# A change to a kernel

A Trainium2 kernel in Tile. Each change is traced through the code before it is run; then its result is given, and at the end why.

## The inputs

From the reference program:

~~~python
D_MODEL = 1024
BATCH = 1
SEQ = 2048
DEPTH = 2
N_MIXERS = 2
EPS = 1e-6
GLA_HEADS = 4
GLA_DK = D_MODEL // 2
GLA_DV = D_MODEL
GLA_HEAD_DK = GLA_DK // GLA_HEADS
GLA_HEAD_DV = GLA_DV // GLA_HEADS
GLA_GATE_RANK = 16
GLA_GATE_TAU = 16.0
GLA_CHUNK = 64
GLA_IN = 2 * GLA_DK + 2 * GLA_DV + GLA_GATE_RANK
CONV_E = D_MODEL
CONV_K = 31
CONV_IN = 3 * CONV_E
N_GLA_LAYERS = (DEPTH + 1) // 2
N_CONV_LAYERS = DEPTH // 2
kernel_name = 'hybrid_gla_conformer_gated'
_drawn_inputs = setup_inputs
def setup_inputs(seed: int = 0) -> dict:
    key = jax.random.key(seed)
    ks = jax.random.split(key, 16)
    f32 = jnp.float32
    nrm = lambda k, shape, s: jax.random.normal(k, shape, f32) * s
    return {
        'x': nrm(ks[0], (BATCH, SEQ, D_MODEL), 1.0),
        'norm_w': 1.0 + nrm(ks[1], (DEPTH, D_MODEL), 0.02),
        'final_norm_w': 1.0 + nrm(ks[2], (D_MODEL,), 0.02),
        'gla_w_in': nrm(ks[3], (N_GLA_LAYERS, D_MODEL, GLA_IN), D_MODEL ** -0.5),
        'gla_w_g2': nrm(ks[4], (N_GLA_LAYERS, GLA_GATE_RANK, GLA_DK), GLA_GATE_RANK ** -0.5),
        'gla_b_g': nrm(ks[5], (N_GLA_LAYERS, GLA_DK), 0.02),
        'gla_gn_w': 1.0 + nrm(ks[6], (N_GLA_LAYERS, GLA_DV), 0.02),
        'gla_w_out': nrm(ks[7], (N_GLA_LAYERS, GLA_DV, D_MODEL), GLA_DV ** -0.5),
        'conv_w_in': nrm(ks[8], (N_CONV_LAYERS, D_MODEL, CONV_IN), D_MODEL ** -0.5),
        'conv_dw_w': nrm(ks[9], (N_CONV_LAYERS, CONV_K, CONV_E), CONV_K ** -0.5),
        'conv_dw_b': nrm(ks[10], (N_CONV_LAYERS, CONV_E), 0.02),
        'conv_ln_w': 1.0 + nrm(ks[11], (N_CONV_LAYERS, CONV_E), 0.02),
        'conv_ln_b': nrm(ks[12], (N_CONV_LAYERS, CONV_E), 0.02),
        'conv_w_out': nrm(ks[13], (N_CONV_LAYERS, CONV_E, D_MODEL), CONV_E ** -0.5),
    }
def setup_inputs(seed=0):
    import zlib
    import numpy as np
    out = dict(_drawn_inputs(seed))
    spreads = {}
    factors = {'final_norm_w': 2.785,
     'gla_b_g': 8.0,
     'gla_gn_w': 5.079,
     'conv_dw_b': 5.21,
     'conv_ln_w': 8.0,
     'conv_ln_b': 8.0}
    for name, (base, spread) in spreads.items():
        noise = np.random.default_rng([zlib.crc32(name.encode()), seed]).standard_normal(out[name].shape)
        drawn = base * np.exp(spread * noise) if base else spread * noise
        out[name] = __import__('jax').numpy.asarray(drawn.astype(out[name].dtype))
    for name, factor in factors.items():
        out[name] = (out[name] * factor).astype(out[name].dtype)
    return out
~~~

## The kernel

This version passes the check below.

~~~python
from contextlib import ExitStack
import concourse.bass as bass
import concourse.tile as tile
from concourse import mybir
from concourse._compat import with_exitstack
F32 = mybir.dt.float32
F32R = mybir.dt.float32r
I32 = mybir.dt.int32
AF = mybir.ActivationFunctionType
ALU = mybir.AluOpType
P = 128
D = 1024
T = 2048
TH = 1024
NB = 512
KT = D // P
HEADS = 4
CK = 64
EPS = 1e-6
TAU = 16.0
DK = 128
DV = 256
TAPS = 31
HALO = 15
SIDE = 4
PRIO = 100
C_NW1, C_NW2, C_FW, C_BG, C_GN, C_DWB, C_LNW, C_LNB, C_DWE, C_DWO = (
    0, 8, 16, 24, 28, 36, 44, 52, 60, 188)
C_COLS = 308
@with_exitstack
def kernel_body(
    ctx: ExitStack,
    tc: tile.TileContext,
    xT: bass.AP,
    wall: bass.AP,
    wg: bass.AP,
    wg2: bass.AP,
    cst: bass.AP,
    ident_d: bass.AP,
    masks_d: bass.AP,
    out: bass.AP,
):
    nc = tc.nc
    act, dve, pool, pe, sp = nc.scalar, nc.vector, nc.gpsimd, nc.tensor, nc.sync
    x1d = tc.dram_tile((D, T), F32, name="x1_scratch")
    gd = tc.dram_tile((2, D, TH), F32, name="g_scratch")
    szd = tc.dram_tile((2, D, TH), F32, name="sz_scratch")
    yd = tc.dram_tile((D, TH), F32, name="y_scratch")
    const = ctx.enter_context(tc.tile_pool(name="const", bufs=1))
    actp = ctx.enter_context(tc.tile_pool(name="actp", bufs=16))
    wp = ctx.enter_context(tc.tile_pool(name="wp", bufs=2))
    small = ctx.enter_context(tc.tile_pool(name="small", bufs=4))
    ps_mm = ctx.enter_context(tc.tile_pool(name="ps_mm", bufs=3, space=bass.MemoryType.PSUM))
    ps_b = ctx.enter_context(tc.tile_pool(name="ps_b", bufs=2, space=bass.MemoryType.PSUM))
    ps_m = ctx.enter_context(tc.tile_pool(name="ps_m", bufs=3, space=bass.MemoryType.PSUM))
    def mm_bank():
        return ps_mm.tile([P, NB], F32, name="mm")
    def b_bank():
        return ps_b.tile([P, NB], F32, name="pb")
    def m_bank():
        return ps_m.tile([P, NB], F32, name="pm")
    def cc(base, j, n=1):
        return C[:, base + j:base + j + n]
    C = const.tile([P, C_COLS], F32, name="C")
    sp.dma_start(out=C, in_=cst)
    ident = const.tile([P, P], F32, name="ident")
    ones = const.tile([P, P], F32, name="ones")
    pool.memset(ones, 1.0)
    mhalf = const.tile([P, 8], F32, name="mhalf")
    pool.memset(mhalf, -0.5)
    rt = const.tile([P, 16], F32, name="rt")
    r2 = const.tile([P, 16], F32, name="r2")
    e2 = const.tile([P, 16], F32, name="e2")
    halo = const.tile([P, KT, 2, HALO], F32, name="halo")
    pool.memset(halo, 0.0)
    bcar = const.tile([P, KT], F32, name="bcar")
    pool.tensor_copy(bcar, cc(C_DWB, 0, 8))
    dwb2 = const.tile([P, KT], F32, name="dwb2")
    dwc = const.tile([P, KT, 16], F32, name="dwc")
    U = [("u", j) for j in range(8)]
    Z = [("z", j) for j in range(4)]
    SCHED = [U[:3] + Z[:1] + U[3:5] + Z[1:2] + U[5:7] + Z[2:3] + U[7:] + Z[3:]] * 2
    order = list(range(0, 16)) * 2
    for sched in SCHED:
        order += [16 + j if s == "u" else 24 + j for s, j in sched]
    order += list(range(28, 32)) * 4
    wstate = {"next": 0, "ready": []}
    def load_unit():
        i = wstate["next"]
        if i >= len(order):
            return
        wstate["next"] = i + 1
        u = order[i]
        wh = wp.tile([P, KT, 256], F32R, name="wh")
        wl = wp.tile([P, KT, 256], F32R, name="wl")
        for s in range(2):
            ks = slice(4 * s, 4 * s + 4)
            raw = wp.tile([P, 4, 256], F32, name="wr")
            sp.dma_start(out=raw, in_=wall[u].rearrange("p (k c) -> p k c", c=256)[:, ks, :])
            act.activation(wh[:, ks, :], raw, AF.Copy)
            pool.tensor_tensor(wl[:, ks, :], raw, wh[:, ks, :].bitcast(F32), ALU.subtract)
        wstate["ready"].append((u, wh, wl))
    def next_unit(expect):
        with tc.high_priority(offset=PRIO):
            while len(wstate["ready"]) < 2 and wstate["next"] < len(order):
                load_unit()
        u, wh, wl = wstate["ready"].pop(0)
        assert u == expect, (u, expect)
        return wh, wl
    def mm3(ps, terms):
        n = len(terms)
        i = 0
        for sh, sl, mh, ml in terms:
            for s, m in ((sh, mh), (sh, ml), (sl, mh)):
                pe.matmul(ps, s, m, start=(i == 0), stop=(i == 3 * n - 1))
                i += 1
    def proj_f(ps, w, c0, a):
        wh, wl = w
        mm3(ps, [(wh[:, k, c0:c0 + P], wl[:, k, c0:c0 + P], a[k][0], a[k][1]) for k in range(KT)])
    def proj_t(ps, w, a, j):
        wh, wl = w
        s = slice(j * P, (j + 1) * P)
        mm3(ps, [(a[k][0][:, s], a[k][1][:, s], wh[:, k, :], wl[:, k, :]) for k in range(KT)])
    def act_pair():
        return (actp.tile([P, NB], F32R, name="ah"), actp.tile([P, NB], F32R, name="al"))
    def inv_rms(acc, v4, r4, scale=1.0 / D):
        ps = m_bank()
        for j in range(4):
            pe.matmul(ps[:, j:j + 1], acc[:, j * P:(j + 1) * P], ones[:, 0:1], start=True, stop=True)
        dve.tensor_scalar(v4, ps[:, 0:4], scale, EPS, ALU.mult, ALU.add)
        pool.tensor_tensor(r4, v4, mhalf[:, 0:4], ALU.pow)
    def broadcast(r4, pl, tag):
        dg = pl.tile([P, NB], F32, name=tag, **({"bufs": 4} if tag == "b2" else {}))
        dve.tensor_tensor(
            dg.rearrange("p (a b) -> p a b", b=P), ident[:, None, :].to_broadcast([P, 4, P]),
            r4[:, :, None].to_broadcast([P, 4, P]), ALU.mult)
        ps = m_bank()
        pe.matmul(ps, ones, dg, start=True, stop=True)
        return ps
    def factor(q, pl, tag, dst):
        ps = broadcast(rt[:, q:q + 4], pl, tag)
        act.activation(dst, ps, AF.Copy)
        return dst
    def split(src):
        hi, lo = act_pair()
        act.activation(hi, src, AF.Copy)
        dve.tensor_tensor(lo, src, hi.bitcast(F32), ALU.subtract)
        return hi, lo
    def prep_x1(hf, rbs, temp):
        a = [[], []]
        for b in range(2):
            t0 = hf * TH + b * NB
            for k in range(KT):
                xr = temp()
                sp.dma_start(out=xr, in_=x1d[k * P:(k + 1) * P, t0:t0 + NB])
                dve.scalar_tensor_tensor(xr, xr, cc(C_NW2, k), rbs[b], ALU.mult, ALU.mult)
                a[b].append(split(xr))
        return a
    def accumulate(acc, sq, first):
        if not first:
            pool.tensor_tensor(acc, acc, sq, ALU.add)
    l1 = ExitStack()
    s2 = l1.enter_context(tc.tile_pool(name="s2", bufs=22))
    l1p = l1.enter_context(tc.tile_pool(name="l1p", bufs=1))
    l1c = l1.enter_context(tc.tile_pool(name="l1c", bufs=1))
    def t2():
        return s2.tile([P, NB], F32, name="t2")
    S = [l1c.tile([P, DV], F32, name=f"S{h}") for h in range(HEADS)]
    wgs = l1c.tile([P, KT, P], F32R, name="wgs")
    g2t = l1c.tile([96, HEADS * DK], F32R, name="g2t")
    wgr = l1c.tile([P, KT, 16], F32, name="wgr")
    g2r = l1c.tile([96, HEADS * DK], F32, name="g2r")
    masks = l1c.tile([P, 192], I32, name="masks")
    scanm = l1c.tile([P, NB], F32, name="scanm")
    pool.memset(scanm, 1.0)
    pool.memset(scanm.rearrange("p (a c) -> p a c", c=CK)[:, :, 0:1], 0.0)
    sT = [l1c.tile([P, P], F32, name=f"sT{i}") for i in range(3)]
    for t in sT:
        pool.memset(t, 0.0)
    def load_small():
        sp.dma_start(out=wgr, in_=wg)
        wgv = wgs.rearrange("p k (r s j) -> p k r s j", r=4, s=2)
        for r in range(4):
            act.activation(wgv[:, :, r, 0, :], wgr, AF.Copy)
        for r in range(4):
            dve.tensor_tensor(wgv[:, :, r, 1, :], wgr, wgv[:, :, r, 0, :].bitcast(F32), ALU.subtract)
    def load_small2():
        sp.dma_start(out=ident, in_=ident_d)
        sp.dma_start(out=g2r, in_=wg2)
        sp.dma_start(out=masks, in_=masks_d)
        act.activation(g2t, g2r, AF.Copy)
        dve.tensor_tensor(g2t[64:96], g2r[64:96], g2t[64:96].bitcast(F32), ALU.subtract)
        pool.tensor_tensor(dwb2, cc(C_DWB, 0, 8), cc(C_DWB, 0, 8), ALU.add)
        dwe = cc(C_DWE, 0, 128).rearrange("p (k m) -> p k m", m=16)
        dwo = cc(C_DWO, 0, 120).rearrange("p (k m) -> p k m", m=15)
        pool.tensor_tensor(dwc[:, :, 1:16], dwe[:, :, 1:16], dwo, ALU.add)
        pool.tensor_copy(dwc[:, :, 0:1], dwe[:, :, 0:1])
    def prep_x(hf):
        a, acc = [[], []], []
        for b in range(2):
            t0 = hf * TH + b * NB
            sa = l1p.tile([P, NB], F32, name="acc", bufs=2)
            for k in range(KT):
                hi, lo = act_pair()
                raw = t2()
                sp.dma_start(out=raw, in_=xT[k * P:(k + 1) * P, t0:t0 + NB])
                sq = sa if k == 0 else t2()
                act.activation(hi, raw, AF.Copy, scale=cc(C_NW1, k))
                act.activation(sq, raw, AF.Square)
                accumulate(sa, sq, k == 0)
                dve.scalar_tensor_tensor(lo, raw, cc(C_NW1, k), hi.bitcast(F32), ALU.mult, ALU.subtract)
                a[b].append((hi, lo))
            acc.append(sa)
        return a, acc
    def gate_low(hf, a, acc):
        g3s = []
        for b in range(2):
            q = hf * 8 + b * 4
            v4, r4 = small.tile([P, 4], F32, name="v4"), rt[:, q:q + 4]
            inv_rms(acc[b], v4, r4)
            pool.tensor_tensor(r2[:, q:q + 4], r4, r4, ALU.mult)
            dve.tensor_scalar(e2[:, q:q + 4], v4, EPS * DK, None, ALU.mult)
            rb = broadcast(r4, s2, "t2")
            rbs = t2()
            act.activation(rbs[0:96], rb[0:96], AF.Copy)
            ps = mm_bank()
            n = 0
            for k in range(KT):
                for m in a[b][k]:
                    pe.matmul(ps, wgs[:, k, :], m, start=(n == 0), stop=(n == 15))
                    n += 1
            gv = t2()
            dve.tensor_tensor(gv[0:96], ps[0:96], rbs[0:96], ALU.mult)
            g3 = l1p.tile([96, NB], F32R, name="g3", bufs=2)
            act.activation(g3, gv[0:96], AF.Copy)
            dve.tensor_tensor(g3[32:64], gv[32:64], g3[32:64].bitcast(F32), ALU.subtract)
            g3s.append(g3)
        return g3s
    def gate(h, g3):
        ps = m_bank()
        pe.matmul(ps, g2t[:, h * DK:(h + 1) * DK], g3, start=True, stop=True)
        ab, mn, bb, E = t2(), t2(), t2(), t2()
        act.activation(ab, ps, AF.Abs, bias=cc(C_BG, h))
        dve.tensor_scalar(mn, ps, cc(C_BG, h), 0.0, ALU.add, ALU.min)
        act.activation(ab, ab, AF.Exp, scale=-1.0)
        act.activation(ab, ab, AF.Ln, bias=1.0)
        pool.tensor_tensor(mn, mn, ab, ALU.subtract)
        dve.tensor_tensor_scan(bb, scanm, mn, 0.0, ALU.mult, ALU.add)
        act.activation(E, bb, AF.Exp, scale=1.0 / TAU)
        act.activation(bb, bb, AF.Exp, scale=-1.0 / TAU)
        return E, bb
    def qk(h, w, a_b, EE):
        E, Ei = EE
        Ev = E.rearrange("p (i s c) -> p i s c", s=2, c=CK)
        q_ps = mm_bank()
        proj_f(q_ps, w, 0, a_b)
        Q = l1p.tile([P, 4, 3, CK], F32, name="Q", bufs=3)
        dve.tensor_tensor(Q[:, :, 0:3:2, :], q_ps.rearrange("p (i s c) -> p i s c", s=2, c=CK), Ev, ALU.mult)
        dve.tensor_tensor(
            Q[:, :, 1, :], Q[:, :, 2, :], Ev[:, :, 0, CK - 1:CK].to_broadcast([P, 4, CK]), ALU.mult)
        k_ps = mm_bank()
        proj_f(k_ps, w, P, a_b)
        ki, kd = t2(), t2()
        dve.tensor_tensor(ki, k_ps, Ei, ALU.mult)
        kiv = ki.rearrange("p (i s c) -> p i s c", s=2, c=CK)
        kdv = kd.rearrange("p (i s c) -> p i s c", s=2, c=CK)
        eA = Ev[:, :, 0, CK - 1:CK].to_broadcast([P, 4, CK])
        eB = Ev[:, :, 1, CK - 1:CK].to_broadcast([P, 4, CK])
        pool.tensor_tensor(kdv[:, :, 0, :], kiv[:, :, 0, :], eA, ALU.mult)
        pool.tensor_tensor(kdv[:, :, 0, :], kdv[:, :, 0, :], eB, ALU.mult)
        pool.tensor_tensor(kdv[:, :, 1, :], kiv[:, :, 1, :], eB, ALU.mult)
        dec = l1p.tile([P, 4], F32, name="dec", bufs=4)
        pool.tensor_tensor(dec, Ev[:, :, 0, CK - 1], Ev[:, :, 1, CK - 1], ALU.mult)
        kt_ps = m_bank()
        for j in range(4):
            pe.transpose(kt_ps[:, j * P:(j + 1) * P], kd[:, j * P:(j + 1) * P], ident)
        kT = t2()
        act.activation(kT, kt_ps, AF.Copy)
        return Q, ki, kT, dec
    cnt = [0]
    late = []
    def run_late(n):
        while len(late) > n:
            late.pop(0)()
    def core(hf, h, i, v, sz, qkb, sink):
        Q, ki, kT, dec = qkb
        j = i % 4
        js = slice(j * P, (j + 1) * P)
        first = hf == 0 and i == 0
        st = sT[cnt[0] % 3]
        cnt[0] += 1
        def scores():
            s_ps = m_bank()
            pe.matmul(s_ps[:, 0:192], ki[:, js], Q[:, j].rearrange("p s c -> p (s c)"), start=True, stop=True)
            dve.copy_predicated(st[0:CK, :], masks[0:CK, 0:P], s_ps[0:CK, 0:P])
            dve.copy_predicated(st[CK:P, CK:P], masks[CK:P, P:P + CK], s_ps[CK:P, P:P + CK])
        def mix():
            o_ps = b_bank()[:, 0:DV]
            if not first:
                pe.matmul(o_ps, Q[:, j, 0:2].rearrange("p s c -> p (s c)"), S[h], start=True, stop=False)
            pe.matmul(o_ps, st, v, start=first, stop=True)
            if not (hf == 1 and i == 7):
                kv = b_bank()[:, 0:DV]
                pe.matmul(kv, kT[:, js], v, start=True, stop=True)
                if first:
                    dve.tensor_copy(S[h], kv)
                else:
                    dve.scalar_tensor_tensor(S[h], S[h], dec[:, j:j + 1], kv, ALU.mult, ALU.add)
            g = l1p.tile([P, DV], F32, name="g", bufs=3)
            ss = small.tile([P, 1], F32, name="ss")
            act.activation(g, o_ps, AF.Square, scale=1.0 / 16.0, accum_out=ss)
            pool.tensor_tensor(ss, ss, e2[:, hf * 8 + i:hf * 8 + i + 1], ALU.add)
            pool.tensor_tensor(ss, ss, mhalf[:, 0:1], ALU.pow)
            dve.scalar_tensor_tensor(g, o_ps, ss, sz, ALU.mult, ALU.mult)
            sink["g", i] = g
        def turn():
            g = sink.pop(("g", i))
            if i % 2 == 0:
                sink["t"] = m_bank()
            gt = sink["t"]
            for c in range(2):
                o = c * 256 + (i % 2) * P
                pe.transpose(gt[:, o:o + P], g[:, c * P:(c + 1) * P], ident)
            if i % 2 == 1:
                st = t2()
                for c in range(2):
                    cs = slice(c * 256, (c + 1) * 256)
                    act.activation(st[:, cs], gt[:, cs], AF.Copy, scale=cc(C_GN, 2 * h + c))
                if h < HEADS - 1:
                    for c in range(2):
                        r0 = (2 * h + c) * P
                        sp.dma_start(
                            out=gd[hf, r0:r0 + P, (i - 1) * P:(i + 1) * P],
                            in_=st[:, c * 256:(c + 1) * 256])
                else:
                    sink["stage"].append(st)
        return scores, mix, turn
    def head(hf, h, a, EEs, g3s, stage):
        base = 3 * h
        w = next_unit(base)
        qkb = []
        for b in range(2):
            run_late(1 if b == 0 else 0)
            qkb.append(qk(h, w, a[b], EEs[b]))
        run_late(0)
        w = next_unit(base + 1)
        vs = []
        nxt = []
        for i in range(8):
            ps = mm_bank()[:, 0:DV]
            proj_t(ps, w, a[i // 4], i % 4)
            v = l1p.tile([P, DV], F32, name="v", bufs=10)
            act.activation(v, ps, AF.Copy, scale=r2[:, hf * 8 + i:hf * 8 + i + 1])
            vs.append(v)
            if h < HEADS - 1 and i in (1, 3):
                nxt.append(gate(h + 1, g3s[i // 2]))
        w = next_unit(base + 2)
        sink = {"stage": stage}
        todo = []
        for i in range(8):
            ps = mm_bank()[:, 0:DV]
            proj_t(ps, w, a[i // 4], i % 4)
            sz = l1p.tile([P, DV], F32, name="sz", bufs=4)
            act.activation(sz, ps, AF.Silu, scale=rt[:, hf * 8 + i:hf * 8 + i + 1])
            todo.append(core(hf, h, i, vs[i], sz, qkb[i // 4], sink))
            todo[i][0]()
            if i >= 1:
                todo[i - 1][1]()
            if i >= 2:
                todo[i - 2][2]()
        late.extend([todo[7][1], todo[6][2], todo[7][2]])
        return nxt
    def out1(hf, stage):
        a = [[], []]
        for b in range(2):
            for k in range(KT):
                hi, lo = act_pair()
                if k < 6:
                    raw = t2()
                    sp.dma_start(out=raw, in_=gd[hf, k * P:(k + 1) * P, b * NB:(b + 1) * NB])
                    act.activation(hi, raw, AF.Copy)
                    dve.tensor_tensor(lo, raw, hi.bitcast(F32), ALU.subtract)
                else:
                    for s in range(2):
                        src = stage[b * 2 + s][:, (k - 6) * 256:(k - 5) * 256]
                        ds = slice(s * 256, (s + 1) * 256)
                        act.activation(hi[:, ds], src, AF.Copy)
                        dve.tensor_tensor(lo[:, ds], src, hi[:, ds].bitcast(F32), ALU.subtract)
                a[b].append((hi, lo))
        accs = [l1p.tile([P, NB], F32, name="acc", bufs=2) for _ in range(2)]
        for u in range(4):
            w = next_unit(12 + u)
            for b in range(2):
                t0 = hf * TH + b * NB
                for c in range(2):
                    ch = 2 * u + c
                    xr = t2()
                    sp.dma_start(out=xr, in_=xT[ch * P:(ch + 1) * P, t0:t0 + NB])
                    ps = mm_bank()
                    proj_f(ps, w, c * P, a[b])
                    dve.tensor_tensor(xr, ps, xr, ALU.add)
                    sp.dma_start(out=x1d[ch * P:(ch + 1) * P, t0:t0 + NB], in_=xr)
                    sq = accs[b] if ch == 0 else t2()
                    act.activation(sq, xr, AF.Square)
                    accumulate(accs[b], sq, ch == 0)
        for b in range(2):
            v4 = small.tile([P, 4], F32, name="v4")
            q = hf * 8 + b * 4
            inv_rms(accs[b], v4, rt[:, q:q + 4])
    load_small()
    for hf in range(2):
        if hf == 0:
            load_unit()
        a, acc = prep_x(hf)
        if hf == 0:
            load_small2()
        g3s = gate_low(hf, a, acc)
        stage = []
        EEs = [gate(0, g3s[b]) for b in range(2)]
        for h in range(HEADS):
            EEs = head(hf, h, a, EEs, g3s, stage)
        run_late(0)
        out1(hf, stage)
    a = prep_x1(0, [factor(4 * b, s2, "t2", t2()) for b in range(2)], t2)
    l1.close()
    l2 = ctx
    s2 = l2.enter_context(tc.tile_pool(name="s2b", bufs=4, reuse_waits="tile"))
    l2p = l2.enter_context(tc.tile_pool(name="l2p", bufs=1, reuse_waits="tile"))
    def t2():
        return s2.tile([P, NB], F32, name="t2")
    def b2():
        return l2p.tile([P, NB], F32, name="b2", bufs=4)
    def acc_tile():
        return l2p.tile([P, NB], F32, name="acc", bufs=4)
    def d_tile():
        return l2p.tile([P, NB], F32, name="d", bufs=24)
    bg, bg2 = [], []
    credit = [0.0]
    def bg_step():
        cost = 0.0
        for q in (bg, bg2):
            if q:
                c, fn = q.pop(0)
                cost += c
                fn()
        return cost
    def pump(pe_us, dve_us):
        credit[0] += pe_us - dve_us
        while (bg or bg2) and credit[0] > 0:
            credit[0] -= bg_step()
        if not bg:
            credit[0] = min(credit[0], 0.0)
    def conv(hf, c, u, dst, S1):
        st = {}
        ue, uo = u[:, 0, :], u[:, 1, :]
        def begin():
            s = l2p.tile([P, HALO + NB], F32, name="s", bufs=1)
            pool.tensor_tensor(s, ue, uo, ALU.add)
            st["s"] = s
            pool.tensor_copy(st["B"][:, 0:1], bcar[:, c:c + 1])
        def tap(which, m):
            if which == "A":
                return ue[:, m:m + NB], cc(C_DWE, c * 16 + m)
            if which == "B":
                return uo[:, 1 + m:1 + m + NB], cc(C_DWO, c * 15 + m)
            return st["s"][:, m:m + NB], dwc[:, c, m:m + 1]
        def side(which):
            def fn():
                st[which] = l2p.tile([P, NB + 1], F32, name="conv" + which, bufs=2)
                acc = st["p" + which] = st[which][:, 1:NB + 1]
                for m in range(SIDE):
                    src, w = tap(which, m)
                    p = acc if m == 0 else l2p.tile([P, NB], F32, name="prod", bufs=2)
                    if m == 0 and which == "B":
                        act.activation(p, src, AF.Identity, scale=w, bias=cc(C_DWB, c))
                    else:
                        act.activation(p, src, AF.Copy, scale=w)
                    if m > 0:
                        pool.tensor_tensor(acc, acc, p, ALU.add)
            return fn
        def chain(which, m0, m1, n):
            def fn():
                first = 0 if which == "C" else SIDE
                if m0 == first:
                    st["ps"] = b_bank()
                ps = st["ps"]
                for m in range(m0, m1):
                    src, w = tap(which, m)
                    dstm = ps
                    if m == n - 1 and which != "C":
                        dstm = st["p" + which]
                    if m > first:
                        dve.scalar_tensor_tensor(dstm, src, w, ps, ALU.mult, ALU.add)
                    elif which == "C":
                        dve.scalar_tensor_tensor(dstm, src, w, st["pA"], ALU.mult, ALU.subtract)
                    else:
                        dve.scalar_tensor_tensor(dstm, src, w, st["p" + which], ALU.mult, ALU.add)
            return fn
        def even():
            d = d_tile()
            pool.tensor_tensor(d, st["pA"], st["B"][:, 0:NB], ALU.add)
            dst[0].append(d)
            pool.tensor_copy(bcar[:, c:c + 1], st["B"][:, NB:NB + 1])
        def odd():
            d = d_tile()
            dve.scalar_tensor_tensor(
                d, st["ps"], dwb2[:, c:c + 1], st["B"][:, 1:NB + 1], ALU.add, ALU.subtract)
            dst[1].append(d)
        def sums():
            for p in range(2):
                if c == 0:
                    continue
                if c == 1:
                    t = acc_tile()
                    pool.tensor_tensor(t, dst[p][0], dst[p][1], ALU.add)
                    S1.append(t)
                else:
                    pool.tensor_tensor(S1[p], S1[p], dst[p][c], ALU.add)
        items = []
        for which, n in (("A", 16), ("B", 15), ("C", 16)):
            m0 = 0 if which == "C" else SIDE
            while m0 < n:
                m1 = min(n, m0 + 4)
                items.append((0.6 * (m1 - m0), chain(which, m0, m1, n)))
                m0 = m1
            if which == "B":
                items.append((0.0, even))
        items.append((0.7, odd))
        items.append((0.0, sums))
        for fn in (side("A"), side("B"), begin):
            fn()
        return items
    def layernorm(hf, dst, S1, y_out):
        st = {"rb": [None, None]}
        def mean(p):
            def fn():
                ps = m_bank()
                pe.matmul(ps, ones, S1[p], start=True, stop=True)
                mu = b2()
                act.activation(mu, ps, AF.Copy, scale=-1.0 / D)
                st[("mu", p)] = mu
            return fn
        def centre(p, k):
            def fn():
                d = dst[p][k]
                eng = pool if (k % 2 == 0 and hf == 0) else dve
                eng.tensor_tensor(d, d, st[("mu", p)], ALU.add)
                if k == 0:
                    sq = st[("S2", p)] = S1[p]
                else:
                    sq = b2()
                act.activation(sq, d, AF.Square)
                if k > 0:
                    add = dve if (k % 2 == 0 or (hf == 1 and k > 4)) else pool
                    add.tensor_tensor(st[("S2", p)], st[("S2", p)], sq, ALU.add)
            return fn
        def scale(p):
            def fn():
                v4, r4 = small.tile([P, 4], F32, name="v4"), small.tile([P, 4], F32, name="r4")
                inv_rms(st[("S2", p)], v4, r4)
                ps = broadcast(r4, l2p, "b2")
                rb = b2()
                act.activation(rb, ps, AF.Copy)
                st[("rb", p)] = rb
            return fn
        def norm(k):
            def fn():
                sil = [b2(), b2()]
                for p in range(2):
                    d = dst[p][k]
                    dve.tensor_tensor(d, d, st[("rb", p)], ALU.mult)
                    for b in range(2):
                        act.activation(
                            sil[b].rearrange("p (t s) -> p t s", s=2)[:, :, p], d[:, b * 256:(b + 1) * 256],
                            AF.Silu, scale=cc(C_LNW, k), bias=cc(C_LNB, k))
                for b in range(2):
                    z = b2()
                    sp.dma_start(out=z, in_=szd[hf, k * P:(k + 1) * P, b * NB:(b + 1) * NB])
                    (pool if hf == 0 or b == 1 else dve).tensor_tensor(z, z, sil[b], ALU.mult)
                    y_out(k, b, z)
            return fn
        items = []
        for p in range(2):
            items.append((0.0, mean(p)))
        for k in range(KT):
            for p in range(2):
                items.append((0.6 if k % 2 else 0.0, centre(p, k)))
        for p in range(2):
            items.append((0.7, scale(p)))
        for k in range(KT):
            items.append((1.2, norm(k)))
        return items
    def in2(hf, sched, a, y_out):
        dst, S1 = [[], []], []
        for n, (kind, j) in enumerate(sched):
            if hf == 0 and n == len(sched) - 2:
                for b in range(2):
                    rbs.append(factor(8 + 4 * b, l2p, "b2", acc_tile()))
            if kind == "u":
                w = next_unit(16 + j)
                u = l2p.tile([P, 2, HALO + NB], F32, name="u", bufs=3)
                pool.tensor_copy(u[:, :, 0:HALO], halo[:, j])
                for b in range(2):
                    with tc.high_priority(offset=PRIO):
                        g_ps = mm_bank()
                        proj_f(g_ps, w, P, a[b])
                        sg = t2()
                        act.activation(sg, g_ps, AF.Sigmoid)
                        a_ps = mm_bank()
                        proj_f(a_ps, w, 0, a[b])
                        o = HALO + b * 256
                        dve.tensor_tensor(
                            u[:, :, o:o + 256].rearrange("p s t -> p t s"),
                            a_ps.rearrange("p (t s) -> p t s", s=2),
                            sg.rearrange("p (t s) -> p t s", s=2), ALU.mult)
                    pump(10.4, 0.65)
                if hf == 0:
                    pool.tensor_copy(halo[:, j], u[:, :, NB:NB + HALO])
                bg.extend(conv(hf, j, u, dst, S1))
                if j == KT - 1:
                    q = bg2 if hf == 0 else bg
                    bg.append((0.0, lambda: q.extend(layernorm(hf, dst, S1, y_out))))
            else:
                w = next_unit(24 + j)
                for b in range(2):
                    for c in range(2):
                        ch = 2 * j + c
                        with tc.high_priority(offset=PRIO):
                            ps = mm_bank()
                            proj_f(ps, w, c * P, a[b])
                            z = t2()
                            act.activation(z, ps, AF.Silu)
                        sp.dma_start(out=szd[hf, ch * P:(ch + 1) * P, b * NB:(b + 1) * NB], in_=z)
                        pump(5.2, 0.0)
    def out2(hf, a):
        for b in range(2):
            t0 = hf * TH + b * NB
            xs = []
            acc = acc_tile()
            for u in range(4):
                w = next_unit(28 + u)
                for c in range(2):
                    ch = 2 * u + c
                    with tc.high_priority(offset=PRIO):
                        xr = d_tile()
                        sp.dma_start(out=xr, in_=x1d[ch * P:(ch + 1) * P, t0:t0 + NB])
                        ps = mm_bank()
                        proj_f(ps, w, c * P, a[b])
                        dve.tensor_tensor(xr, ps, xr, ALU.add)
                    sq = acc if ch == 0 else t2()
                    act.activation(sq, xr, AF.Square)
                    accumulate(acc, sq, ch == 0)
                    xs.append(xr)
                    pump(5.2, 0.6)
            v4, r4 = small.tile([P, 4], F32, name="v4"), small.tile([P, 4], F32, name="r4")
            inv_rms(acc, v4, r4)
            rb = broadcast(r4, s2, "t2")
            for k in range(KT):
                dve.scalar_tensor_tensor(xs[k], xs[k], cc(C_FW, k), rb, ALU.mult, ALU.mult)
                sp.dma_start(out=out[k * P:(k + 1) * P, t0:t0 + NB], in_=xs[k])
            pump(0.0, 4.8)
    spilled = []
    def y_spill(k, b, z):
        spilled.append((k, b))
        sp.dma_start(out=yd[k * P:(k + 1) * P, b * NB:(b + 1) * NB], in_=z)
    yb = [[], []]
    rbs = []
    def y_keep(k, b, z):
        yb[b].append(split(z))
    in2(0, SCHED[0], a, y_spill)
    with tc.high_priority(offset=PRIO):
        a = prep_x1(1, rbs, t2)
    in2(1, SCHED[1], a, y_keep)
    while len(spilled) < 2 * KT:
        bg_step()
    a = [[], []]
    for b in range(2):
        for k in range(KT):
            raw = t2()
            sp.dma_start(out=raw, in_=yd[k * P:(k + 1) * P, b * NB:(b + 1) * NB])
            a[b].append(split(raw))
    out2(0, a)
    while bg:
        bg_step()
    out2(1, yb)
def _launch(arrays, outs, body):
    import numpy as np
    import concourse.bacc as bacc
    from concourse.bass_utils import run_bass_kernel_spmd
    nc = bacc.Bacc("TRN2", target_bir_lowering=False, num_devices=1)
    args = []
    feed = {}
    for name, a in arrays.items():
        a = np.ascontiguousarray(a)
        feed[f"in_{name}_dram"] = a
        args.append(nc.dram_tensor(f"in_{name}_dram", a.shape, mybir.dt.from_np(a.dtype), kind="ExternalInput").ap())
    for i, shape in enumerate(outs):
        args.append(nc.dram_tensor(f"out_{i}_dram", shape, F32, kind="ExternalOutput").ap())
    with tile.TileContext(nc, schedule_with_timeline_sim=True) as tc:
        body(tc, *args)
    r = run_bass_kernel_spmd(nc, [feed], core_ids=[0])
    return [r.results[0][f"out_{i}_dram"] for i in range(len(outs))]
def kernel(x, norm_w, final_norm_w, gla_w_in, gla_w_g2, gla_b_g, gla_gn_w, gla_w_out,
           conv_w_in, conv_dw_w, conv_dw_b, conv_ln_w, conv_ln_b, conv_w_out):
    import numpy as np
    w1, wo1 = np.asarray(gla_w_in)[0], np.asarray(gla_w_out)[0]
    w2, wo2 = np.asarray(conv_w_in)[0], np.asarray(conv_w_out)[0]
    units = []
    for h in range(HEADS):
        units.append(np.concatenate([w1[:, h * 128:(h + 1) * 128], w1[:, 512 + h * 128:512 + (h + 1) * 128]], 1))
        units.append(w1[:, 1024 + h * 256:1024 + (h + 1) * 256])
        units.append(w1[:, 2048 + h * 256:2048 + (h + 1) * 256])
    units += [wo1[:, j * 256:(j + 1) * 256] for j in range(4)]
    for c in range(8):
        units.append(np.concatenate([w2[:, c * 128:(c + 1) * 128], w2[:, 1024 + c * 128:1024 + (c + 1) * 128]], 1))
    units += [w2[:, 2048 + j * 256:2048 + (j + 1) * 256] for j in range(4)]
    units += [wo2[:, j * 256:(j + 1) * 256] for j in range(4)]
    wall = np.stack([u.reshape(KT, P, 256).transpose(1, 0, 2).reshape(P, KT * 256) for u in units])
    def cols(v):
        return np.asarray(v).reshape(-1, P).T
    dw = np.asarray(conv_dw_w)[0].T.reshape(KT, P, TAPS).transpose(1, 0, 2)
    cst = np.concatenate([
        cols(np.asarray(norm_w)[0]), cols(np.asarray(norm_w)[1]), cols(final_norm_w),
        cols(np.asarray(gla_b_g)[0]), cols(np.asarray(gla_gn_w)[0]), cols(np.asarray(conv_dw_b)[0]),
        cols(np.asarray(conv_ln_w)[0]), cols(np.asarray(conv_ln_b)[0]),
        dw[:, :, 0::2].reshape(P, KT * 16), dw[:, :, 1::2].reshape(P, KT * 15)], 1)
    tri = (np.arange(CK)[:, None] <= np.arange(CK)[None, :]).astype(np.int32)
    masks = np.concatenate([np.tile(tri, (2, 1)), np.ones((P, CK), np.int32), np.tile(tri, (2, 1))], 1)
    arrays = {
        "xT": np.asarray(x)[0].T,
        "wall": wall,
        "wg": w1[:, 3072:].reshape(KT, P, 16).transpose(1, 0, 2),
        "wg2": np.tile(np.asarray(gla_w_g2)[0], (6, 1)),
        "cst": cst,
        "ident": np.eye(P, dtype=np.float32),
        "masks": masks,
    }
    (o,) = _launch(arrays, [(D, T)], kernel_body)
    return np.ascontiguousarray(o.T)[None]
~~~

## The check

Each version is built for the chip and then run in the instruction-level simulator with its race detector on. The run must end, and the outputs must be finite and agree with the reference within bounds. A version can fail by a data race, a semaphore race, a deadlock, NaN or inf, wrong values, a read of memory that it has not written, or a refusal by the build. The simulator fills memory that was never written with NaN and refuses most reads of bytes that still belong to an earlier tile. Tile gives a tile its slot at its first write; tiles of one tag take their slots in the order in which the code first writes them, while other ready work may be reordered; a deadlock over slots is found when the kernel is built.

## Change 1, to the kernel above

~~~diff
--- before.py
+++ after.py
@@ -23,7 +23,7 @@
 TAPS = 31
 HALO = 15
 SIDE = 4
-PRIO = 100
+PRIO = 5000
 C_NW1, C_NW2, C_FW, C_BG, C_GN, C_DWB, C_LNW, C_LNB, C_DWE, C_DWO = (
     0, 8, 16, 24, 28, 36, 44, 52, 60, 188)
 C_COLS = 308
@@ -446,7 +446,7 @@
         return cost
     def pump(pe_us, dve_us):
         credit[0] += pe_us - dve_us
-        while (bg or bg2) and credit[0] > 0:
+        while bg or bg2:
             credit[0] -= bg_step()
         if not bg:
             credit[0] = min(credit[0], 0.0)
~~~

### Trace

1. The hunks.
 - `PRIO = 100` becomes `5000`. It touches weight loads (`wr`, `wh`, `wl`), the projections in `in2` and `out2` (`mm`, `t2`, `d`), and `prep_x1(1, ...)` (`t2`, `ah`, `al`).
 - `pump` loses `credit[0] > 0`. It alters when conv and layernorm items are emitted, which moves tiles of tags `conv*`, `d`, `acc`, `b2`, `ah`, `al`, the `pb` and `pm` banks, and DRAM `szd` and `yd`.

2. PRIO. Can a larger offset misorder slots? Tiles of one tag are still first written in code order, and `while len(wstate["ready"]) < 2` still limits the weights traced ahead to two units. The offset changes the choice among ready work and moves no data edge. Nothing wrong found here.

3. New emission order in `in2(0)`. The schedule is u0 u1 u2 z0 u3 u4 z1 u5 u6 z2 u7 z3.
 - First trip: u0, both pumps find empty lists, then `bg.extend(conv(...))`. At u1, b=0, the pump empties conv 0 entirely.
 - Middle trip: conv 4, queued after u4, is emptied at the first pump of z1.
 - Last trip: after u7, `bg.append((0.0, lambda: q.extend(layernorm(...))))`. The first pump of z3 (b=0, c=0, ch=6) runs conv 7, then the lambda, then all of layernorm, because the loop also continues on `bg2`.

4. Does layernorm read `szd` before it is written? At that pump z3 has written only `szd[0, 768:896, 0:512]`. `norm(6)` with b=1 and `norm(7)` with both b read `szd[hf, k * P:(k + 1) * P, ...]`, whose writes come later in the code. Tile derives dependencies from code order, so those writes wait for the reads. In both halves this is a read of scratch that was never written. It is a real fault, but it shows only on execution.

5. Tag `b2`, 4 slots. In `norm`, rb0, rb1, two `sil` and `z` make five tiles. Is that a cycle? The multiplies `dve.tensor_tensor(d, d, st[("rb", p)], ALU.mult)` for all k need no new `b2` slot and may be scheduled ahead, which releases both rb tiles. `z` then gets a slot.

6. Tags `d` (24) and `acc` (4). Half 0 holds 16 `d`; half 1 needs 16 more, and half 0's norm frees its own earlier in the code. For `acc`, two S1 and two `rbs` tiles fill four. Half 1's S1 can reuse half 0's S1 after its scale, or the slots of the `rbs` tiles after `prep_x1(1, ...)`. These close.

7. Tags `ah` and `al`, 16 slots each (`actp`, bufs=16). In `in2(1)` the 16 pairs of `a` fill them. At z3's first pump, `y_keep` runs `yb[b].append(split(z))` 16 times, through `act_pair()`. These wait for the last readers of `a`: three more projections in z3. Those need `mm` banks, `t2` slots (three `z`, four slots) and an already loaded weight unit. Their matmuls and Silu need nothing from `y_keep`, so `a` is released. The delayed `szd` writes only wait for norm reads. No cycle at this point.

8. After `in2(1)`: `yb` holds 16 pairs, all slots of both tags. `spilled` already counts 16, so `while len(spilled) < 2 * KT` does nothing. Next in the code, `a[b].append(split(raw))` asks for 16 more `ah`/`al` pairs. The readers of `yb` are only in `out2(1, yb)`, the last call. Hence the first `split(raw)` waits for a matmul of `out2(1)`.

9. Can `out2(1)` run ahead of `out2(0)`? `order += list(range(28, 32)) * 4` gives 16 units; each `out2` takes 8 (two b, four u). `wh` and `wl` have `bufs=2`. `out2(0)` consumes the first 8, and its `proj_f(ps, w, c * P, a[b])` reads the `a` that has no slot. Units for `out2(1)` are first written later under the same tag, so they wait for `out2(0)` to free the two slots. The chain closes: `a` waits for `yb` release, release waits for `out2(1)` matmuls, those wait for weights, weights wait for `out2(0)`, and that waits for `a`. The `mm` banks are also taken in code order.

10. Check against the old loop: there, paced by credit, items of half 1 could remain in `bg` past the `split(raw)` loop, and `while bg: bg_step()` before `out2(1, yb)` emitted what was left. The removed condition was what allowed `yb` to be written after `a`.

11. Ranking. The slot cycle of steps 8 and 9 holds on every schedule, since no reordering can break same-tag first-write order, and it is met while the build allocates slots. The unwritten `szd` read of step 4 would need a simulation that is not reached. The forecast is a deadlock over `ah`/`al` against `wh`/`wl`, found at build.

Verdict before the run: it deadlocks (chance of passing: 2 in 100).

### Result

The version deadlocked.

~~~text
DeadlockException: Deadlock detected!
Tile wr_13286 (needed by I-13287, InstDMACopy from kernel.py::99) is waiting for a slot of tag 'wr' (without tag= or offset=, a tile's tag is its name) of pool 'wp' (bufs=2); all of that tag's slots are held by wr_13214, wr_13218.
Tile wh_13212 (needed by I-13216, InstActivation from kernel.py::100) is waiting for a slot of tag 'wh' (without tag= or offset=, a tile's tag is its name) of pool 'wp' (bufs=2); all of that tag's slots are held by wh_12600, wh_13142.
Tile d_14100 (needed by I-14101, InstDMACopy from kernel.py::646) is waiting for a slot of tag 'd' (without tag= or offset=, a tile's tag is its name) of pool 'l2p' (bufs=24); all of that tag's slots are held by d_13152, d_13181, d_13222, d_13253, d_13294, d_13325, d_13366, d_13397, d_13468, d_13497, d_13538, d_13569, d_13610, d_13641, d_13682, d_13713, d_13784, d_13813, d_13854, d_13885, d_13926, d_13957, d_13998, d_14029.
Tile ah_13047 (needed by I-13049, InstActivation from kernel.py::146) is waiting for a slot of tag 'ah' (without tag= or offset=, a tile's tag is its name) of pool 'actp' (bufs=16); all of that tag's slots are held by ah_12796, ah_12803, ah_12818, ah_12825, ah_12840, ah_12847, ah_12862, ah_12869, ah_12884, ah_12891, ah_12906, ah_12913, ah_12928, ah_12935, ah_12950, ah_12957.
Tile t2_13069 (needed by I-13070, InstDMACopy from kernel.py::680) is waiting for a slot of tag 't2' (without tag= or offset=, a tile's tag is its name) of pool 's2b' (bufs=4); all of that tag's slots are held by t2_13045, t2_13051, t2_13057, t2_13063.
If the tiles on a line above must be live at the same time, raise bufs= for their tag or give some of them another tag.
  line 738, in kernel: (o,) = _launch(arrays, [(D, T)], kernel_body)
  line 699, in _launch: with tile.TileContext(nc, schedule_with_timeline_sim=True) as tc:
~~~

## Trying a fix

Steps 8 and 9 hold: `ah_13047` waits on 16 `yb` tiles, `ah_12796` to `ah_12957`; `wh_13212` waits behind `wh_12600` and `wh_13142`. Step 4's `szd` read is the second fault. Queuing `layernorm` after the schedule loop cures both and keeps the eager pump.

~~~diff
--- before.py
+++ after.py
@@ -618,7 +618,4 @@
                     pool.tensor_copy(halo[:, j], u[:, :, NB:NB + HALO])
                 bg.extend(conv(hf, j, u, dst, S1))
-                if j == KT - 1:
-                    q = bg2 if hf == 0 else bg
-                    bg.append((0.0, lambda: q.extend(layernorm(hf, dst, S1, y_out))))
             else:
                 w = next_unit(24 + j)
@@ -633,4 +630,5 @@
                         sp.dma_start(out=szd[hf, ch * P:(ch + 1) * P, b * NB:(b + 1) * NB], in_=z)
                         pump(5.2, 0.0)
+        (bg2 if hf == 0 else bg).extend(layernorm(hf, dst, S1, y_out))
     def out2(hf, a):
         for b in range(2):
~~~

Half 0's layernorm is now emitted at the first pump of `in2(1)`, half 1's at the first pump of `out2(0)`, after all `szd` stores and after the 16 `split(raw)` pairs. `yb` then waits only for `out2(0)` matmuls. During its first pass, 16 `dst` tiles plus 8 `xr` tiles fill the 24 `d` slots exactly. The risk is the five-tile `b2` need in `norm`, unchanged from the passing kernel. Chance of passing: 87 in 100.

The patched version passed the check.

The patched version passed, though not run on a chip. The pass confirms that the slot cycle is gone with `PRIO = 5000` and the eager `pump` both kept, and that no read of unwritten `szd` remains. It gives up emitting `layernorm` at the pumps of z3: in each half the code places it after the whole of `in2`. The two faults had no separate run.

## Why change 1 failed

The deciding rule is the stated slot rule: tiles of one tag get slots in code order. With all 16 slots of `ah` and `al` held by `yb`, not one pair of the new `a` can be written. A few `yb` pairs ahead would not be enough to show a cycle, because the first pass of `out2(0)` reads only the 8 pairs of `a[0]` and then frees them. The credit test protected this place before the change by pacing.

The `szd` fault has its own rule: Tile orders accesses as the code writes them, so a load placed before its store reads memory that was never written, and the store waits for it. The check refuses such a read once it runs.

On a chip. The build stops while the instructions are being ordered, so no program exists and nothing reaches a chip.

The trace in hindsight. Steps 8 and 9 decided it and hold. The `t2`, `wr` and `d` lines of the message are consequences, the 24 `d` holders being likely three passes of 8. Step 10's account of the old pacing was argued, not run; the old kernel's pass supports it. The doubts of steps 5 to 7 are settled as far as this: no `b2`, `acc` or `mm` tile is in the message, the `yb` tiles that hold the `ah` slots show that `in2(1)` had released its own `a`, and the patched version passed. Step 4's unwritten `szd` read was real in the code but not run. The patched version does not have it, because each `layernorm` is queued after the last `szd` store of its half.

To carry over. When a change emits deferred work earlier, list the tiles that work keeps live and compare them with the next first writes of the same tag. If the kept tiles leave too few slots for those writes, and their own readers come after those writes and depend on them, by data or, as here with `wh`, through the slots of another tag, the slots deadlock. Check too that whatever the moved work reads is still written before it in the code.
